# A change to a kernel

A Trainium2 kernel in Tile. Each change is traced through the code before it is run; then its result is given, and at the end why.

## The inputs

From the reference program:

~~~python
D_MODEL = 2048
BATCH = 1
SEQ = 256
DEPTH = 1
DEC_BATCH = 1
DEC_SEQ = 64
PAST_LEN = 256
CHUNK = 64
Q_BLOCK = 128
SB_HEAD_DIM = 128
SB_HEADS = D_MODEL // 256
SB_WIDTH = SB_HEADS * SB_HEAD_DIM
SGU_GROUP_DIM = 128
SGU_GROUPS = D_MODEL // 256
SGU_WIDTH = SGU_GROUPS * SGU_GROUP_DIM
SGU_LEN = 128
D_FF = -(-8 * D_MODEL // (3 * 256)) * 256
IN_COLS = 3 * SB_WIDTH + 2 * SGU_WIDTH + 2 * D_MODEL
EPS = 1e-6
kernel_name = "stickbreak_sgu_hybrid_stream_step"
_drawn_inputs = setup_inputs
def setup_inputs(seed: int = 0) -> dict:
    key = jax.random.key(seed)
    ks = jax.random.split(key, 20)
    f32 = jnp.float32
    n = lambda k, shape, s: (jax.random.normal(k, shape, f32) * s)
    return {
        "x_prompt": n(ks[0], (BATCH, SEQ, D_MODEL), 1.0),
        "x_sample": n(ks[1], (DEC_BATCH, DEC_SEQ, D_MODEL), 1.0),
        "cache_k": n(ks[2], (DEPTH, DEC_BATCH, PAST_LEN, SB_HEADS, SB_HEAD_DIM), 1.0),
        "cache_v": n(ks[3], (DEPTH, DEC_BATCH, PAST_LEN, SB_HEADS, SB_HEAD_DIM), 1.0),
        "norm_mix": 1.0 + n(ks[4], (DEPTH, D_MODEL), 0.02),
        "w_in": n(ks[5], (DEPTH, D_MODEL, IN_COLS), D_MODEL ** -0.5),
        "b_gate": n(ks[6], (DEPTH, 2 * D_MODEL), 0.02),
        "sgu_norm": 1.0 + n(ks[7], (DEPTH, SGU_WIDTH), 0.02),
        "w_spatial": n(ks[8], (DEPTH, SGU_GROUPS, SGU_LEN, SGU_LEN), SGU_LEN ** -0.5),
        "b_spatial": 1.0 + n(ks[9], (DEPTH, SGU_GROUPS, SGU_LEN), 0.1),
        "w_branch_a": n(ks[10], (DEPTH, SB_WIDTH, D_MODEL), SB_WIDTH ** -0.5),
        "w_branch_b": n(ks[11], (DEPTH, SGU_WIDTH, D_MODEL), SGU_WIDTH ** -0.5),
        "w_out": n(ks[12], (DEPTH, D_MODEL, D_MODEL), D_MODEL ** -0.5),
        "norm_ffn": 1.0 + n(ks[13], (DEPTH, D_MODEL), 0.02),
        "w_gate_up": n(ks[14], (DEPTH, D_MODEL, 2 * D_FF), D_MODEL ** -0.5),
        "w_down": n(ks[15], (DEPTH, D_FF, D_MODEL), D_FF ** -0.5),
        "norm_final": 1.0 + n(ks[16], (D_MODEL,), 0.02),
    }
def setup_inputs(seed=0):
    import zlib
    import numpy as np
    out = dict(_drawn_inputs(seed))
    spreads = {}
    factors = {'norm_mix': 2.743, 'b_gate': 8.0, 'sgu_norm': 2.84, 'norm_ffn': 4.174, 'norm_final': 2.903}
    for name, (base, spread) in spreads.items():
        noise = np.random.default_rng([zlib.crc32(name.encode()), seed]).standard_normal(out[name].shape)
        drawn = base * np.exp(spread * noise) if base else spread * noise
        out[name] = __import__('jax').numpy.asarray(drawn.astype(out[name].dtype))
    for name, factor in factors.items():
        out[name] = (out[name] * factor).astype(out[name].dtype)
    return out
~~~

## The kernel

This version passes the check below.

~~~python
from contextlib import ExitStack
import concourse.bass as bass
import concourse.tile as tile
from concourse import mybir
from concourse.bass_isa import ReduceOp
from concourse.masks import make_identity
from concourse._compat import with_exitstack
F32 = mybir.dt.float32
F32R = mybir.dt.float32r
U16 = mybir.dt.uint16
AF = mybir.ActivationFunctionType
ALU = mybir.AluOpType
P = 128
TP = 256
TS = 64
T = TP + TS
D = 2048
KD = D // P
H = 8
HALF = 8
FF = 5632
KF = FF // P
SLICES = ((0, 16), (16, 16), (32, 12))
PAST = 256
EPS = 1e-6
NEG = -1.0e30
QSCALE = 128.0 ** -0.5
WARM = 8
@with_exitstack
def stream_step(ctx: ExitStack, tc: tile.TileContext, xT, w_in, w_a, w_b, w_out, w_gu, w_down,
                gains, ws_t, bs, ck_t, cv, y_t, k_t, v_t, sv_t):
    nc = tc.nc
    pool = lambda name, bufs=1, **kw: ctx.enter_context(tc.tile_pool(name=name, bufs=bufs, **kw))
    const = pool("const")
    wraw = pool("wraw", 3)
    wsplit = pool("wsplit", 4)
    big = pool("big")
    tmp = pool("tmp", 2)
    psum = pool("psum", space=bass.MemoryType.PSUM)
    def acc():
        return psum.tile([P, 512], F32, tag="acc", bufs=3, name="acc")
    def aux():
        return psum.tile([P, 512], F32, tag="aux", bufs=4, name="aux")
    def aux1():
        return psum.tile([P, 512], F32, tag="aux1", bufs=1, name="aux1")
    state = {"tick": 0, "n": 0, "more": None}
    later: dict[int, list] = {}
    def at(tick, fn, *a):
        assert tick > state["tick"], (tick, state["tick"])
        later.setdefault(tick, []).append((fn, a))
    def tick():
        state["tick"] += 1
        for fn, a in later.pop(state["tick"], ()):
            fn(*a)
    def halved(raw, n):
        wh = wsplit.tile([P, HALF * P], F32R, tag="wh", name="wh")
        wl = wsplit.tile([P, HALF * P], F32R, tag="wl", name="wl")
        nc.scalar.copy(out=wh[:, : n * P], in_=raw[:, : n * P])
        nc.vector.tensor_tensor(out=wl[:, : n * P], in0=raw[:, : n * P],
                                in1=wh[:, : n * P].bitcast(F32), op=ALU.subtract)
        return wh, wl
    def weights(src, n):
        state["n"] += 1
        if state["more"] is not None and state["n"] > 3 and state["n"] % 2 == 0:
            raw = state["more"].tile([P, HALF * P], F32, tag="raw2", bufs=3, name="raw2")
        else:
            raw = wraw.tile([P, HALF * P], F32, tag="raw", name="raw")
        nc.sync.dma_start(out=raw[:, : n * P], in_=src)
        return halved(raw, n)
    def product(ps, w, j, x, first, last):
        wh, wl = w
        a, b = wh[:, j * P : (j + 1) * P], wl[:, j * P : (j + 1) * P]
        nc.tensor.matmul(ps[:, :T], a, x[0], start=first, stop=False)
        nc.tensor.matmul(ps[:, :T], a, x[1], start=False, stop=False)
        nc.tensor.matmul(ps[:, :T], b, x[0], start=False, stop=last)
    def block(src, act):
        ps = acc()
        nk = len(act)
        for k0 in range(0, nk, HALF):
            n = min(HALF, nk - k0)
            w = weights(src[:, k0 * P : (k0 + n) * P], n)
            for j in range(n):
                product(ps, w, j, act[k0 + j], k0 + j == 0, k0 + j == nk - 1)
            tick()
        return ps[:, :T]
    def slot(tag):
        return big.tile([P, T], F32R, tag=tag, bufs=32, name=tag)
    def pair(name, shape=(2, T), dt=F32):
        return big.tile([P, *shape], dt, tag="D", bufs=24, name=name)
    def gained(src, gain):
        hi, lo = slot("A"), slot("A")
        nc.scalar.activation(out=hi, in_=src, func=AF.Copy, scale=gain)
        nc.vector.scalar_tensor_tensor(out=lo, in0=src, scalar=gain, in1=hi.bitcast(F32),
                                       op0=ALU.mult, op1=ALU.subtract)
        return hi, lo
    def t320(tag, bufs=2, dt=F32):
        return tmp.tile([P, T], dt, tag=tag, bufs=bufs, name=tag)
    ones = const.tile([P, P], F32, name="ones")
    nc.gpsimd.memset(ones, 1.0)
    gain = const.tile([P, 88], F32, name="gain")
    nc.scalar.dma_start(out=gain, in_=gains)
    g_mix, g_ffn, g_fin = gain[:, 0:16], gain[:, 16:32], gain[:, 32:48]
    g_sgu, b_gate = gain[:, 48:56], gain[:, 56:88]
    eps_t = const.tile([P, 1], F32, name="eps_t")
    nc.gpsimd.memset(eps_t, EPS)
    warm = const.tile([P, 1], F32, name="warm")
    nc.scalar.activation(out=warm, in_=eps_t, func=AF.Square)
    ident = const.tile([P, P], F32, name="ident")
    make_identity(nc, ident)
    def refine(r, ms, e):
        nc.vector.scalar_tensor_tensor(out=e, in0=ms, scalar=-0.5, in1=r, op0=ALU.mult, op1=ALU.mult)
        nc.vector.tensor_tensor(out=e, in0=e, in1=r, op=ALU.mult)
        nc.vector.scalar_tensor_tensor(out=r, in0=e, scalar=1.5, in1=r, op0=ALU.add, op1=ALU.mult)
    def rms(name, total, width):
        whole = t320("whole", 1)
        nc.gpsimd.partition_all_reduce(whole, total, P, ReduceOp.add)
        r = const.tile([P, T], F32, tag="rms", bufs=2, name=name)
        nc.scalar.activation(out=r, in_=whole, func=AF.Abs_reciprocal_sqrt, bias=eps_t, scale=1.0 / width)
        ms = t320("ev")
        nc.vector.tensor_scalar(out=ms, in0=whole, scalar1=1.0 / width, scalar2=EPS, op0=ALU.mult, op1=ALU.add)
        refine(r, ms, t320("bb"))
        return r
    class Squares:
        def __init__(self, name):
            self.total = const.tile([P, T], F32, tag="total", bufs=2, name=name)
            self.n = 0
        def add(self, src):
            if self.n == 0:
                nc.scalar.activation(out=self.total, in_=src, func=AF.Square)
            else:
                sq = t320("sq", 1)
                nc.scalar.activation(out=sq, in_=src, func=AF.Square)
                nc.vector.tensor_tensor(out=self.total, in0=self.total, in1=sq, op=ALU.add)
            self.n += 1
    got = {}
    attn: dict[int, dict] = {0: {}}
    first = [[acc(), aux(), aux()], [acc(), aux(), aux()]]
    totx = const.tile([P, T], F32, tag="total", bufs=2, name="totx")
    dummy = aux1()
    for _ in range(WARM):
        nc.tensor.matmul(dummy[:, :P], ones, ones, start=True, stop=True)
    xp, xs, squares = {}, [], []
    raw_ctx = ExitStack()
    rpool = raw_ctx.enter_context(tc.tile_pool(name="first", bufs=1))
    def load_x(i, a=0, b=2):
        if i not in xp:
            xp[i] = pair("x")
        nc.sync.dma_start(out=xp[i][:, a:b, :], in_=xT[:, 2 * i + a : 2 * i + b, :])
    def load_w(b0, nb, c, n):
        raw = rpool.tile([P, HALF * P], F32, tag="raw1", bufs=9, name="raw1")
        nc.sync.dma_start(out=raw[:, : nb * n * P].rearrange("p (b k) -> p b k", b=nb),
                          in_=w_in[b0 : b0 + nb, :, c * P : (c + n) * P].rearrange("b p k -> p b k"))
        return raw
    def square(i):
        if i == 0:
            squares.append(pair("sqx"))
            nc.scalar.activation(out=squares[0], in_=xp[0], func=AF.Square)
        else:
            t = pair("xx")
            nc.scalar.activation(out=t, in_=xp[i], func=AF.Square)
            nc.vector.tensor_tensor(out=squares[0], in0=squares[0], in1=t, op=ALU.add)
    tiles = [(0, 1, 0, 2), (1, 1, 0, 2), (H, 2, 0, 2), (2 * H, 2, 0, 2)]
    tiles += [(b * H, 2, 2, 2) for b in range(3)]
    tiles += [(b * H, 2, c, 4) for c in (4, 8, 12) for b in range(3)]
    behind = {1: ((0, 1, 2),), 2: ((1,),), 5: ((2,),), 6: ((3,),), 7: ((4,),), 8: ((5,),), 9: ((6,),), 10: ((7,),)}
    done_squares = {4: (0,), 7: (1, 2), 8: (3,), 10: (4,), 11: (5,), 12: (6, 7)}
    with tc.manual_schedule(engines={mybir.EngineType.SP}):
        load_x(0, 0, 1)
        for i, (b0, nb, c, n) in enumerate(tiles):
            raw = load_w(b0, nb, c, n)
            for more in behind.get(i, ()):
                load_x(*more)
            if i == len(tiles) - 1:
                for name, src in (("ck", ck_t[:, 0 : 2 * PAST]), ("cv", cv[:, :, 0 : 2 * P])):
                    attn[0][name] = t = pair(name, (2, PAST))
                    nc.sync.dma_start(out=t if name == "cv" else t.rearrange("p h t -> p (h t)"), in_=src)
            if i == 0:
                xs.append(gained(xp[0][:, 0, :], g_mix[:, 0:1]))
                lead = halved(raw, n)
                continue
            w = halved(raw, nb * n)
            for m in range(len(xs), c + n):
                xs.append(gained(xp[m // 2][:, m % 2, :], g_mix[:, m : m + 1]))
            if c + n == KD and b0 == 0:
                nc.vector.tensor_tensor(out=totx, in0=squares[0][:, 0, :], in1=squares[0][:, 1, :], op=ALU.add)
                got["rx"] = rms("rx", totx, D)
            if i == 1:
                for j in range(n):
                    for h, a in enumerate((lead, w)):
                        product(first[h][0], a, j, xs[j], j == 0, False)
                continue
            for b in range(nb):
                for j in range(n):
                    product(first[(b0 + b) % H][(b0 + b) // H], w, n * b + j, xs[c + j], c + j == 0, c + j == KD - 1)
            for m in done_squares.get(i, ()):
                square(m)
    raw_ctx.close()
    def gated(t):
        nc.vector.tensor_copy(t, got["rx"][:, 0:1])
    att_ctx = ExitStack()
    apool = att_ctx.enter_context(tc.tile_pool(name="attn", bufs=1))
    state["more"] = apool
    mask = apool.tile([P, 4, P], F32, name="mask")
    nc.gpsimd.memset(mask, 0.0)
    for i in (0, 2, 3):
        nc.gpsimd.affine_select(out=mask[:, i, :], in_=mask[:, i, :], pattern=[[-1, P]], base=0,
                                channel_multiplier=1, compare_op=ALU.is_gt, fill=NEG)
    nc.gpsimd.memset(mask[64:128, 3, 0:64], NEG)
    NA = 9 * P
    SEGMENTS = ((0, 128), (128, 384), (384, 512), (512, 768), (768, 1152))
    def att_load(p):
        s = attn[p]
        s["ck"] = pair("ck", (2, PAST))
        nc.gpsimd.dma_start(out=s["ck"].rearrange("p h t -> p (h t)"),
                            in_=ck_t[:, 2 * p * PAST : (2 * p + 2) * PAST])
        s["cv"] = pair("cv", (2, 2 * P))
        nc.gpsimd.dma_start(out=s["cv"], in_=cv[:, :, 2 * p * P : (2 * p + 2) * P])
    wst = apool.tile([P, H, P], F32, name="wst")
    bsb = apool.tile([P, H, P], F32, name="bsb")
    wd = apool.tile([P, H // 2, P], F32, name="wd")
    def mix_load():
        nc.gpsimd.dma_start(out=wst.rearrange("p g t -> p (g t)"), in_=ws_t)
        nc.gpsimd.memset(wst[64:128, :, 0:64], 0.0)
        nc.gpsimd.dma_start(out=bsb.rearrange("p g t -> p (g t)"), in_=bs.to_broadcast([P, H * P]))
        nc.gpsimd.memset(wd, 0.0)
        by = ws_t.rearrange("p (a j t) -> p a j t", j=2, t=P)
        for j in range(2):
            nc.gpsimd.dma_start(out=wd[64 * j : 64 * j + 64, :, 64 * j : 64 * j + 64],
                                in_=by[0:64, :, j, 0:64])
    def turn_begin(t2):
        hw = t2.bitcast(U16).rearrange("p j (t w) -> p j t w", w=2)
        flat = pair("flat", (2, 5 * P), U16)
        for i in range(2):
            c = nc.scalar.copy(out=flat[:, i, 0:512].rearrange("p (j t) -> p j t", j=2), in_=hw[:, :, 0:TP, 1 - i])
            if i == 0:
                tc.keep_in_program_order(c)
            nc.scalar.copy(out=flat[:, i, 512:640].rearrange("p (j t) -> p j t", j=2), in_=hw[:, :, TP:T, 1 - i])
        turned = pair("turned", (2, 5, P), U16)
        nc.sync.dma_start_transpose(out=turned.rearrange("p i b d -> p (i b) d"),
                                      in_=flat.rearrange("p i t -> p (i t)"))
        return turned
    def turn_end(turned):
        rows = pair("rows", (5, P))
        hw = rows.rearrange("p b d -> p (b d)").bitcast(U16).rearrange("p (n w) -> p n w", w=2)
        for i in range(2):
            nc.vector.tensor_copy(hw[:, :, 1 - i], turned[:, i].rearrange("p b d -> p (b d)"))
        return rows
    def apart(src, n):
        hi, lo = pair("hi", (2, n), F32R), pair("lo", (2, n), F32R)
        nc.scalar.copy(out=hi, in_=src)
        nc.vector.tensor_tensor(out=lo, in0=src, in1=hi.bitcast(F32), op=ALU.subtract)
        return hi, lo
    def three(ps, a, x, stop):
        nc.tensor.matmul(ps, a[0], x[0], start=True, stop=False)
        nc.tensor.matmul(ps, a[0], x[1], start=False, stop=False)
        nc.tensor.matmul(ps, a[1], x[0], start=False, stop=stop)
    def att_scores(p):
        s = attn[p]
        q, k, ck = s["q"], s["k"], s["ck"]
        zb, zc = [aux(), aux()], aux()
        for j in range(2):
            nc.tensor.matmul(zb[j][:, 0:128], q[:, j, 0:128], k[:, j, 0:128], start=True, stop=True)
            three(zb[j][:, 128:384], [s[n][:, j, :] for n in ("qh", "ql")], [s[n][:, j, :] for n in ("kh", "kl")], True)
        nc.tensor.matmul(zc[:, 256:384], s["qs"], k[:, :, TP:T], start=True, stop=True)
        for j in range(2):
            nc.tensor.matmul(zc[64 * j : 64 * j + 64, 0:256], s["qs"][:, 64 * j : 64 * j + 64], ck[:, j, :], start=True, stop=True)
        w = s["w"] = apool.tile([P, NA], F32, tag="w", name="w")
        e = s["e"] = apool.tile([P, NA], F32, tag="e", name="e")
        flat = mask.rearrange("p i t -> p (i t)")
        for j in range(2):
            nc.vector.tensor_tensor(out=w[:, j * 384 : (j + 1) * 384], in0=zb[j][:, 0:384], in1=flat[:, 0:384], op=ALU.add)
        nc.scalar.copy(out=w[:, 768:1024], in_=zc[:, 0:256])
        nc.vector.tensor_tensor(out=w[:, 1024:NA], in0=zc[:, 256:384], in1=flat[:, 384:512], op=ALU.add)
        if p in (0, 3):
            tc.keep_in_program_order(nc.scalar.preload_act_table_set("natural_log_exp_and_others"))
        nc.scalar.activation(out=e, in_=w, func=AF.Abs)
        nc.scalar.activation(out=e, in_=e, func=AF.Exp, scale=-1.0)
        nc.scalar.activation(out=e, in_=e, func=AF.Ln, bias=1.0)
    def att_sums(p):
        s = attn[p]
        w, e = s["w"], s["e"]
        c = s["c"] = apool.tile([P, NA], F32, tag="c", name="c")
        for r in (slice(0, 768), slice(768, NA)):
            nc.vector.scalar_tensor_tensor(out=e[:, r], in0=w[:, r], scalar=0.0, in1=e[:, r], op0=ALU.max, op1=ALU.add)
            for a, b in SEGMENTS:
                if r.start <= a < r.stop:
                    back = slice(b - 1, a - 1 if a else None, -1)
                    nc.vector.tensor_tensor_scan(out=c[:, back], data0=e[:, back], data1=e[:, back],
                                                 initial=0.0, op0=ALU.add, op1=ALU.max)
            nc.vector.tensor_tensor(out=w[:, r], in0=w[:, r], in1=c[:, r], op=ALU.subtract)
    def att_weights(p):
        w = attn[p]["w"]
        tc.keep_in_program_order(nc.scalar.activation(out=w, in_=w, func=AF.Exp))
        att_plane(p, 0)
    def att_plane(p, i):
        s = attn[p]
        hw = s["w"].bitcast(U16).rearrange("p (n w) -> p n w", w=2)
        flat = s["e"].bitcast(U16).rearrange("p (i n) -> p i n", i=2)
        to = s["c"].bitcast(U16).rearrange("p (i n) -> p i n", i=2)
        tc.keep_in_program_order(nc.scalar.copy(out=flat[:, i, :], in_=hw[:, :, 1 - i]))
        nc.sync.dma_start_transpose(out=to[:, i, :].rearrange("p (b q) -> p b q", q=P), in_=flat[:, i, :])
    def att_join(p):
        s = attn[p]
        hw = s["w"].bitcast(U16).rearrange("p (n w) -> p n w", w=2)
        to = s["c"].bitcast(U16).rearrange("p (i n) -> p i n", i=2)
        for i in range(2):
            nc.vector.tensor_copy(hw[:, :, 1 - i], to[:, i, :])
        s["vn"] = turn_end(s["turned"])
        s["w0"] = apart(s["w"][:, 0:768].rearrange("p (j t) -> p j t", j=2)[:, :, 0:256], 256)
        s["v0"] = apart(s["vn"][:, 0:4, :].rearrange("p (j i) d -> p j i d", j=2)[:, :, 0, :], 128)
    def att_values(p):
        attn[p]["turned"] = turn_begin(attn[p]["v"])
    def att_out(p):
        s = attn[p]
        wt, vn, cvt = s["w"].rearrange("p (b q) -> p b q", q=P), s["vn"], s["cv"].rearrange("p i (h d) -> p i h d", h=2)
        so, po = aux(), aux()
        nc.tensor.matmul(so[:, 0:P], vn[:, 4, :], wt[:, 8, :], start=True, stop=True, skip_group_check=True)
        for j in range(2):
            for i in range(2):
                nc.tensor.matmul(so[:, 64 * j : 64 * j + 64], cvt[:, i, j, :], wt[:, 6 + i, 64 * j : 64 * j + 64],
                                 start=False, stop=True, skip_group_check=True)
        for j in range(2):
            three(po[:, j * 256 : (j + 1) * 256], [t[:, j, :] for t in s["v0"]],
                  [t[:, j, :] for t in s["w0"]], False)
            nc.tensor.matmul(po[:, j * 256 + 128 : (j + 1) * 256], vn[:, 2 * j + 1, :],
                             wt[:, 3 * j + 2, :], start=False, stop=True)
        hi, lo = pair("ah", dt=F32R), pair("al", dt=F32R)
        for src, r in ((so[:, 0:P], slice(TP, T)), (po, slice(0, TP))):
            v = src.rearrange("p (j t) -> p j t", j=2)
            nc.scalar.copy(out=hi[:, :, r], in_=v)
            nc.vector.tensor_tensor(out=lo[:, :, r], in0=v, in1=hi[:, :, r].bitcast(F32), op=ALU.subtract)
        for j in range(2):
            aT.append((hi[:, j, :], lo[:, j, :]))
        attn.pop(p)
    aT: list = []
    def head_out(name, ps, h):
        s = attn[h // 2]
        if h % 2 == 0:
            s[name] = pair(name)
        o = s[name][:, h % 2, :]
        if name == "q":
            nc.vector.scalar_tensor_tensor(out=o, in0=ps, scalar=QSCALE, in1=got["rx"],
                                           op0=ALU.mult, op1=ALU.mult)
            if h % 2:
                s["qh"], s["ql"] = apart(s["q"][:, :, 128:256], 128)
                s["kh"], s["kl"] = apart(s["k"][:, :, 0:256], 256)
                s["qs"] = tmp.tile([P, P], F32, tag="qs", bufs=1, name="qs")
                nc.scalar.copy(out=s["qs"].rearrange("p (j t) -> p j t", j=2), in_=s["q"][:, :, TP:T])
        else:
            nc.vector.tensor_tensor(out=o, in0=ps, in1=got["rx"], op=ALU.mult)
            nc.gpsimd.dma_start(out=(k_t if name == "k" else v_t)[h], in_=o)
    def attend(p, now):
        at(now + 1, att_scores, p)
        at(now + 3, att_sums, p)
        at(now + 4, att_values, p)
        at(now + 8, att_weights, p)
        at(now + 10, att_plane, p, 1)
        at(now + 11, att_join, p)
        at(now + 12, att_out, p)
    for name, b in (("k", 1), ("q", 0), ("v", 2)):
        for h in range(2):
            head_out(name, first[h][b][:, :T], h)
    at(state["tick"] + 4, mix_load)
    attend(0, state["tick"] + 1)
    for h in range(2, H):
        if h % 2 == 0:
            attn[h // 2] = {}
            at(state["tick"] + 4, att_load, h // 2)
        for name, b in (("k", 1), ("q", 0), ("v", 2)):
            head_out(name, block(w_in[b * H + h], xs), h)
        if h % 2:
            attend(h // 2, state["tick"])
    sq = Squares("sq_v")
    vs, us = [], []
    def half(tiles, g, name):
        if g % 2 == 0:
            tiles.append(pair(name))
        return tiles[g // 2][:, g % 2, :]
    for g in range(H):
        ps = block(w_in[4 * H + g], xs)
        t = t320("ev")
        nc.vector.tensor_tensor(out=t, in0=ps, in1=got["rx"], op=ALU.mult)
        v = half(vs, g, "vs")
        nc.scalar.activation(out=v, in_=t, func=AF.Gelu_apprx_tanh)
        sq.add(v)
    bT: list = []
    turns = {}
    def sgu_norm():
        got["rv"] = rms("rv", sq.total, H * P)
    def sgu_turn(p):
        for j in range(2):
            g, v = 2 * p + j, vs[p][:, j, :]
            nc.vector.scalar_tensor_tensor(out=v, in0=v, scalar=g_sgu[:, g : g + 1], in1=got["rv"],
                                           op0=ALU.mult, op1=ALU.mult)
            nc.gpsimd.dma_start(out=sv_t[g], in_=v[:, TP:T])
        turns[p] = turn_begin(vs[p])
    def sgu_join(p):
        turns[p] = turn_end(turns[p])
    def sgu_mix(p):
        vn = turns.pop(p)
        pg, pd = aux(), aux()
        for j in range(2):
            for c in range(2):
                at0 = (2 * j + c) * P
                nc.tensor.matmul(pg[:, at0 : at0 + P], vn[:, 2 * j + c, :], wst[:, 2 * p + j, :], start=True, stop=True)
        nc.tensor.matmul(pd[:, 0:P], vn[:, 4, :], wd[:, p, :], start=True, stop=True)
        b, u = pair("mix"), us[p]
        bias = bsb[:, 2 * p : 2 * p + 2, :]
        for c in range(2):
            nc.vector.tensor_tensor(out=b[:, :, c * P : (c + 1) * P],
                                    in0=pg.rearrange("p (j c t) -> p j c t", j=2, c=2)[:, :, c, :],
                                    in1=bias, op=ALU.add)
        nc.vector.tensor_tensor(out=b[:, :, TP:T], in0=pd[:, 0:P].rearrange("p (j t) -> p j t", j=2),
                                in1=bias[:, :, 0:TS], op=ALU.add)
        nc.vector.tensor_tensor(out=b, in0=b, in1=u, op=ALU.mult)
        hi, lo = pair("bh", dt=F32R), pair("bl", dt=F32R)
        nc.scalar.copy(out=hi, in_=b)
        nc.vector.tensor_tensor(out=lo, in0=b, in1=hi.bitcast(F32), op=ALU.subtract)
        for j in range(2):
            bT.append((hi[:, j, :], lo[:, j, :]))
    base = state["tick"]
    at(base + 1, sgu_norm)
    for p in range(H // 2):
        at(base + 3 + 4 * p, sgu_turn, p)
        at(base + 5 + 4 * p, sgu_join, p)
        at(base + 6 + 4 * p, sgu_mix, p)
    for g in range(H):
        ps = block(w_in[3 * H + g], xs)
        t = t320("ev")
        nc.vector.tensor_tensor(out=t, in0=ps, in1=got["rx"], op=ALU.mult)
        nc.scalar.activation(out=half(us, g, "us"), in_=t, func=AF.Gelu_apprx_tanh)
    mctx = ExitStack()
    merged = []
    for m in range(KD):
        gate = []
        for i in range(2):
            ps = block(w_in[5 * H + i * KD + m], xs)
            t = t320("ev")
            nc.vector.tensor_tensor(out=t, in0=ps, in1=got["rx"], op=ALU.mult)
            gt = t320(f"gate{i}", 1)
            nc.scalar.activation(out=gt, in_=t, func=AF.Sigmoid, bias=b_gate[:, i * KD + m : i * KD + m + 1])
            gate.append(gt)
        if m == 0:
            state["more"] = None
            att_ctx.close()
            mpool = mctx.enter_context(tc.tile_pool(name="merged", bufs=1))
        ps = block(w_a[m], aT)
        t = t320("mg", 1)
        nc.vector.tensor_tensor(out=t, in0=ps, in1=gate[0], op=ALU.mult)
        ps = block(w_b[m], bT)
        nc.vector.tensor_tensor(out=gate[1], in0=ps, in1=gate[1], op=ALU.mult)
        nc.vector.tensor_tensor(out=t, in0=t, in1=gate[1], op=ALU.add)
        hi = mpool.tile([P, T], F32R, tag="C", bufs=32, name="mh")
        lo = mpool.tile([P, T], F32R, tag="C", bufs=32, name="ml")
        nc.scalar.copy(out=hi, in_=t)
        nc.vector.tensor_tensor(out=lo, in0=t, in1=hi.bitcast(F32), op=ALU.subtract)
        merged.append((hi, lo))
    hs, ypair, hg = [], [], []
    sq = Squares("sq_h")
    for m in range(KD):
        x = t320("xr")
        if m < 2:
            gated(x[:, 0:1])
        nc.gpsimd.dma_start(out=x, in_=xT[:, m, :])
        ps = block(w_out[m], merged)
        hs.append(half(ypair, m, "h"))
        nc.vector.tensor_tensor(out=hs[m], in0=ps, in1=x, op=ALU.add)
        hg.append(gained(hs[m], g_ffn[:, m : m + 1]))
        sq.add(hs[m])
    mctx.close()
    at(state["tick"] + 1, lambda: got.update(rh=rms("rh", sq.total, D)))
    sqf = Squares("sq_f")
    CUT = 192
    CUTS = {"a": slice(0, CUT), "b": slice(CUT, T)}
    late = {}
    def finish(pg, pu):
        t = t320("ev")
        nc.vector.tensor_tensor(out=t, in0=pg, in1=got["rh"], op=ALU.mult)
        nc.scalar.activation(out=t, in_=t, func=AF.Silu)
        u = t320("bb")
        nc.vector.tensor_tensor(out=u, in0=pu, in1=got["rh"], op=ALU.mult)
        nc.vector.tensor_tensor(out=u, in0=u, in1=t, op=ALU.mult)
        a = pair("act", dt=F32R)
        nc.scalar.copy(out=a[:, 0, :], in_=u)
        nc.vector.tensor_tensor(out=a[:, 1, :], in0=u, in1=a[:, 0, :].bitcast(F32), op=ALU.subtract)
        return a
    def gain(m, half):
        r = CUTS[half]
        nc.scalar.activation(out=hs[m][:, r], in_=hs[m][:, r], func=AF.Copy, scale=g_fin[:, m : m + 1])
    def square(m, half, scaled=True):
        r = CUTS[half]
        sq = kept.tile([P, r.stop - r.start], F32, tag=f"sq{half}", bufs=2 if half == "a" else LATE, name="sq")
        nc.scalar.activation(out=sq, in_=hs[m][:, r], func=AF.Square)
        if scaled:
            gain(m, half)
        return sq
    def add(sq, half):
        r = CUTS[half]
        nc.vector.tensor_tensor(out=sqf.total[:, r], in0=sqf.total[:, r], in1=sq, op=ALU.add)
    def both(m, half, ps):
        r = CUTS[half]
        n = r.stop - r.start
        for i in range(2):
            nc.vector.tensor_tensor(out=hs[m][:, r], in0=ps[:, i * n : (i + 1) * n], in1=hs[m][:, r], op=ALU.add)
    def part(ps, half, wh, k, j, first, last):
        r = CUTS[half]
        n = r.stop - r.start
        nc.tensor.matmul(ps[:, : 2 * n].rearrange("p (i t) -> p i t", i=2), wh[:, j * P : (j + 1) * P],
                         act[k][:, :, r], start=first, stop=last)
    def early(m, src):
        low, top = acc(), acc()
        late[m] = []
        for k0 in range(0, n, HALF):
            c = min(HALF, n - k0)
            raw = wraw.tile([P, HALF * P], F32, tag="raw", name="raw")
            nc.sync.dma_start(out=raw[:, : c * P], in_=src[:, k0 * P : (k0 + c) * P])
            wh = kept.tile([P, c * P], F32R, tag=f"wh{k0}", bufs=LATE, name="wh")
            wl = wsplit.tile([P, HALF * P], F32R, tag="wl", name="wl")
            nc.scalar.copy(out=wh, in_=raw[:, : c * P])
            nc.vector.tensor_tensor(out=wl[:, : c * P], in0=raw[:, : c * P], in1=wh.bitcast(F32), op=ALU.subtract)
            for j in range(c):
                k = k0 + j
                nc.tensor.matmul(low[:, :T], wl[:, j * P : (j + 1) * P], act[k][:, 0, :], start=k == 0, stop=k == n - 1)
            for j in range(c):
                k = k0 + j
                part(top, "a", wh, k, j, k == 0, k == n - 1)
                late[m].append((wh, k, j))
            tick()
        nc.vector.tensor_tensor(out=hs[m], in0=low[:, :T], in1=hs[m], op=ALU.add)
        return top
    def rest(m, ps, a, b):
        for wh, k, j in late[m][a:b]:
            part(ps, "b", wh, k, j, k == 0, k == n - 1)
    LATE = 6
    kept = pool("kept")
    for s0, n in SLICES:
        act = []
        for j in range(s0, s0 + n):
            pg = block(w_gu[j], hg)
            pu = block(w_gu[KF + j], hg)
            act.append(finish(pg, pu))
        halves = [(t[:, 0, :], t[:, 1, :]) for t in act]
        final = s0 + n == KF
        for m in range(KD - LATE if final else KD):
            ps = block(w_down[m][:, s0 * P : (s0 + n) * P], halves)
            nc.vector.tensor_tensor(out=hs[m], in0=ps, in1=hs[m], op=ALU.add)
            if not final:
                continue
            if m == 0:
                nc.scalar.activation(out=warm, in_=hs[m][:, 0:1], func=AF.Abs_reciprocal_sqrt, bias=eps_t, scale=0.0)
            sqf.add(hs[m])
            if m == 0:
                nc.vector.tensor_scalar(out=sqf.total, in0=sqf.total, scalar1=EPS * D / P, scalar2=None, op0=ALU.add)
            nc.vector.tensor_scalar(out=hs[m], in0=hs[m], scalar1=g_fin[:, m : m + 1], scalar2=None, op0=ALU.mult)
    for m in range(KD - LATE, KD):
        top = early(m, w_down[m][:, s0 * P : (s0 + n) * P])
        if m < KD - 1:
            both(m, "a", top)
            add(square(m, "a"), "a")
    idle = aux1()
    def spin(c):
        for _ in range(c):
            nc.tensor.matmul(idle[:, :P], ones, ones, start=True, stop=True)
    def one(ps, c, t, start=True, stop=True):
        nc.tensor.matmul(ps[:, c : c + 1], t, ones[:, 0:1], start=start, stop=stop, skip_group_check=True)
    def root(ps, w):
        r, e = (const.tile([P, w], F32, name=f"{x}{w}") for x in "re")
        nc.scalar.activation(out=r, in_=ps[:, 0:w], func=AF.Abs_reciprocal_sqrt, scale=1.0 / D)
        nc.vector.scalar_tensor_tensor(out=e, in0=ps[:, 0:w], scalar=-0.5 / D, in1=r, op0=ALU.mult, op1=ALU.mult)
        nc.vector.tensor_tensor(out=e, in0=e, in1=r, op=ALU.mult)
        nc.vector.scalar_tensor_tensor(out=r, in0=e, scalar=1.5, in1=r, op0=ALU.add, op1=ALU.mult)
        return r
    def store(p, half, rf, queue=nc.sync):
        r = CUTS[half]
        c = r.stop - r.start
        y = ypair[p][:, :, r]
        nc.vector.tensor_tensor(out=y, in0=y, in1=rf[:, None, :c].to_broadcast([P, 2, c]), op=ALU.mult)
        queue.dma_start(out=y_t[:, 2 * p : 2 * p + 2, r], in_=y)
    bank = {}
    def turn(i, a=0, b=None):
        if a == 0:
            bank[i] = aux()
        rest(KD - LATE + i, bank[i], a, n if b is None else b)
    def take(i):
        both(KD - LATE + i, "b", bank[i])
        if i < LATE - 1:
            return square(KD - LATE + i, "b")
    with tc.manual_schedule(engines={mybir.EngineType.PE, mybir.EngineType.DVE, mybir.EngineType.Activation,
                                     mybir.EngineType.SP}):
        turn(0)
        turn(1, 0, 3)
        both(KD - 1, "a", top)
        add(square(KD - 1, "a"), "a")
        sums = acc()
        one(sums, 0, sqf.total[:, 0:P])
        one(sums, 1, sqf.total[:, CUT - P : CUT])
        turn(1, 3)
        both(KD - LATE, "b", bank[0])
        r = root(sums, 2)
        sq0 = square(KD - LATE, "b")
        ra = acc()
        nc.tensor.matmul(ra[:, 0:P], r[:, 0:1].to_broadcast([P, P]), ident, start=True, stop=True)
        nc.tensor.matmul(ra[:, P:CUT], r[:, 1:2].to_broadcast([P, P]), ident[:, 2 * P - CUT : P], start=True, stop=True)
        sq1 = take(1)
        for i in range(2, LATE):
            turn(i)
        store(0, "a", ra)
        add(sq0, "b")
        store(1, "a", ra)
        sq2 = take(2)
        add(sq1, "b")
        store(2, "a", ra)
        sq3 = take(3)
        store(3, "a", ra)
        add(sq2, "b")
        sq4 = take(4)
        store(4, "a", ra)
        take(5)
        sums = acc()
        one(sums, 0, sqf.total[:, CUT:T], True, False)
        one(sums, 0, sq3, False, False)
        one(sums, 0, sq4, False, False)
        sq5 = square(KD - 1, "b", False)
        one(sums, 0, sq5, False, True)
        spin(3)
        store(5, "a", ra)
        store(6, "a", ra)
        r = root(sums, 1)
        gain(KD - 1, "b")
        rb = acc()
        nc.tensor.matmul(rb[:, 0:P], r[:, 0:1].to_broadcast([P, P]), ident, start=True, stop=True)
        for p in range(KD // 2):
            store(p, "b", rb, (nc.sync, nc.scalar)[p % 2])
            if p == 1:
                store(7, "a", ra)
def _blocks(w):
    k, c = w.shape
    return w.reshape(k // P, P, c // P, P).transpose(2, 1, 0, 3).reshape(c // P, P, k)
def _columns(v):
    return v.reshape(-1, P).T
def kernel(**inputs):
    import numpy as np
    import concourse.bacc as bacc
    from concourse.bass_utils import run_bass_kernel_spmd
    a = {k: np.asarray(v) for k, v in inputs.items()}
    x = np.concatenate([a["x_prompt"][0], a["x_sample"][0]], axis=0)
    arrays = {
        "xT": x.T.reshape(KD, P, T).transpose(1, 0, 2),
        "w_in": _blocks(a["w_in"][0]),
        "w_a": _blocks(a["w_branch_a"][0]),
        "w_b": _blocks(a["w_branch_b"][0]),
        "w_out": _blocks(a["w_out"][0]),
        "w_gu": _blocks(a["w_gate_up"][0]),
        "w_down": _blocks(a["w_down"][0]),
        "gains": np.concatenate([_columns(a[n].reshape(-1)) for n in
                                 ("norm_mix", "norm_ffn", "norm_final", "sgu_norm", "b_gate")], axis=1),
        "ws_t": a["w_spatial"][0].transpose(2, 0, 1).reshape(P, H * P),
        "bs": a["b_spatial"][0].reshape(1, H * P),
        "ck_t": a["cache_k"][0, 0].transpose(2, 1, 0).reshape(P, H * PAST),
        "cv": a["cache_v"][0, 0].reshape(2, P, H * P).transpose(1, 0, 2),
    }
    arrays = {n: np.ascontiguousarray(v) for n, v in arrays.items()}
    outs = {"y_t": (P, KD, T), "k_t": (H, P, T), "v_t": (H, P, T), "sv_t": (H, P, TS)}
    nc = bacc.Bacc("TRN2", target_bir_lowering=False, num_devices=1)
    args = [nc.dram_tensor(n, v.shape, F32, kind="ExternalInput").ap() for n, v in arrays.items()]
    args += [nc.dram_tensor(n, s, F32, kind="ExternalOutput").ap() for n, s in outs.items()]
    with tile.TileContext(nc) as tc:
        stream_step(tc, *args)
    r = run_bass_kernel_spmd(nc, [arrays], core_ids=[0]).results[0]
    def rows(t):
        return np.ascontiguousarray(t.transpose(2, 0, 1))
    y, k, v, sv = rows(r["y_t"].transpose(1, 0, 2)), rows(r["k_t"]), rows(r["v_t"]), rows(r["sv_t"])
    return (
        y[:TP].reshape(1, TP, D), y[TP:].reshape(1, TS, D),
        k[:TP].reshape(1, 1, TP, H, P), v[:TP].reshape(1, 1, TP, H, P),
        k[TP:].reshape(1, 1, TS, H, P), v[TP:].reshape(1, 1, TS, H, P),
        sv.reshape(1, 1, TS, H * P),
    )
~~~

## The check

Each version is built for the chip and then run in the instruction-level simulator with its race detector on. The run must end, and the outputs must be finite and agree with the reference within bounds. A version can fail by a data race, a semaphore race, a deadlock, NaN or inf, wrong values, a read of memory that it has not written, or a refusal by the build. The simulator fills memory that was never written with NaN and refuses most reads of bytes that still belong to an earlier tile. Tile gives a tile its slot at its first write; tiles of one tag take their slots in the order in which the code first writes them, while other ready work may be reordered; a deadlock over slots is found when the kernel is built. The race detector takes semaphore waits and drains, with what follows from them, as order. Queue order serves between TensorE's matmuls and transposes, except in the row-tile case below; on another engine it does not order a compute instruction's write after an earlier compute instruction's read, whatever the distance. It also counts as data races, when nothing orders them, two engines on one PSUM bank and 32-partition quadrant, reads included; two matmuls from different row tiles of one tiling mode into one bank and quadrant; and two Pool instructions in which different Q7 cores both read or both write the same 16 partitions, the cores being counted from each operand's start partition. A wait on an engine's compute instruction covers its earlier compute instructions. Most reads of SBUF or PSUM bytes last written under another tensor's name are refused, padding included.

## Change 1, to the kernel above

~~~diff
--- before.py
+++ after.py
@@ -83,16 +83,16 @@
                 product(ps, w, j, act[k0 + j], k0 + j == 0, k0 + j == nk - 1)
             tick()
         return ps[:, :T]
-    def slot(tag):
-        return big.tile([P, T], F32R, tag=tag, bufs=32, name=tag)
     def pair(name, shape=(2, T), dt=F32):
         return big.tile([P, *shape], dt, tag="D", bufs=24, name=name)
-    def gained(src, gain):
-        hi, lo = slot("A"), slot("A")
+    def gained(src, gain, pieces=((0, T, T),)):
+        both = big.tile([P, 2 * T], F32R, tag="A", bufs=16, name="A")
+        hi = both[:, 0:T]
         nc.scalar.activation(out=hi, in_=src, func=AF.Copy, scale=gain)
-        nc.vector.scalar_tensor_tensor(out=lo, in0=src, scalar=gain, in1=hi.bitcast(F32),
-                                       op0=ALU.mult, op1=ALU.subtract)
-        return hi, lo
+        for a, b, to in pieces:
+            nc.vector.scalar_tensor_tensor(out=both[:, to : to + b - a], in0=src[:, a:b], scalar=gain,
+                                           in1=hi[:, a:b].bitcast(F32), op0=ALU.mult, op1=ALU.subtract)
+        return hi, both[:, T : 2 * T], both
     def t320(tag, bufs=2, dt=F32):
         return tmp.tile([P, T], dt, tag=tag, bufs=bufs, name=tag)
     ones = const.tile([P, P], F32, name="ones")
@@ -465,7 +465,7 @@
         ps = block(w_out[m], merged)
         hs.append(half(ypair, m, "h"))
         nc.vector.tensor_tensor(out=hs[m], in0=ps, in1=x, op=ALU.add)
-        hg.append(gained(hs[m], g_ffn[:, m : m + 1]))
+        hg.append(gained(hs[m], g_ffn[:, m : m + 1], ((TP, T, T), (0, TP, T + TS))))
         sq.add(hs[m])
     mctx.close()
     at(state["tick"] + 1, lambda: got.update(rh=rms("rh", sq.total, D)))
@@ -473,17 +473,76 @@
     CUT = 192
     CUTS = {"a": slice(0, CUT), "b": slice(CUT, T)}
     late = {}
-    def finish(pg, pu):
-        t = t320("ev")
-        nc.vector.tensor_tensor(out=t, in0=pg, in1=got["rh"], op=ALU.mult)
+    fctx = ExitStack()
+    fpool = fctx.enter_context(tc.tile_pool(name="ffn", bufs=1))
+    count = [0]
+    def quad(b0, main, done):
+        lows = []
+        for c in range(0, KD, 2):
+            raw = wraw.tile([P, HALF * P], F32, tag="raw", name="raw")
+            nc.sync.dma_start(out=raw.rearrange("p (b k) -> p b k", b=4),
+                              in_=w_gu[b0 : b0 + 4, :, c * P : (c + 2) * P].rearrange("b p k -> p b k"))
+            wh = wsplit.tile([P, HALF * P], F32R, tag="wh", name="wh")
+            if count[0] % 9 < 4:
+                wl = wsplit.tile([P, HALF * P], F32R, tag="wl", name="wl")
+            else:
+                wl = fpool.tile([P, HALF * P], F32R, tag="low", bufs=5, name="low")
+            count[0] += 1
+            nc.scalar.copy(out=wh, in_=raw)
+            nc.vector.tensor_tensor(out=wl, in0=raw, in1=wh.bitcast(F32), op=ALU.subtract)
+            wh = wh.rearrange("p (b k) -> p b k", b=4)
+            lows.append(wl)
+            for j in range(2):
+                k = c + j
+                w, x = wh[:, :, j * P : (j + 1) * P], hg[k][2]
+                for i, at0 in enumerate((0, T + TS, P, T + TS + P, TP)):
+                    nc.tensor.matmul(main[i // 2].rearrange("p (b m) -> p b m", b=4), x[:, at0 : at0 + P], w,
+                                     start=k == 0 and i % 2 == 0, stop=k == KD - 1 and (i % 2 == 1 or i == 4))
+            tick()
+        total = fpool.tile([P, 4, T], F32, tag="sum", bufs=2, name="sum")
+        now = state["tick"]
+        turning = quad_turn(main)
+        for b in range(4):
+            ps = aux1() if b % 2 == 0 else aux()
+            for k in range(KD):
+                at0 = (2 * b + k % 2) * P
+                nc.tensor.matmul(ps[:, :T], lows[k // 2][:, at0 : at0 + P], hg[k][0], start=k == 0, stop=k == KD - 1)
+            nc.scalar.copy(out=total[:, b, :], in_=ps[:, :T])
+            tick()
+        at(now + 5, quad_join, total, *turning)
+        for i in range(2):
+            at(now + 6 + i, done, total, 2 * i)
+        return total
+    def quad_turn(main):
+        flat = fpool.tile([P, 12 * P], F32, tag="flat", name="flat")
+        turned = fpool.tile([P, 2, 12, P], U16, tag="turned", name="turned")
+        planes = flat.bitcast(U16).rearrange("p (i n) -> p i n", i=2)
+        for i in range(2):
+            for c in range(3):
+                hw = main[c].bitcast(U16).rearrange("p (n w) -> p n w", w=2)
+                tc.keep_in_program_order(nc.scalar.copy(out=planes[:, i, c * 512 : (c + 1) * 512], in_=hw[:, :, 1 - i]))
+            nc.scalar.dma_start_transpose(out=turned[:, i], in_=planes[:, i, :])
+        return flat, turned
+    def quad_join(total, flat, turned):
+        rows = flat.bitcast(U16).rearrange("p (b c t w) -> p b c t w", b=4, c=3, w=2)
+        for i in range(2):
+            nc.vector.tensor_copy(rows[:, :, :, :, 1 - i], turned[:, i].rearrange("p (c b) t -> p b c t", c=3))
+        rows = flat.rearrange("p (b t) -> p b t", b=4)
+        nc.vector.tensor_tensor(out=total, in0=rows[:, :, 0:T], in1=total, op=ALU.add)
+        nc.vector.tensor_tensor(out=total[:, :, TP:T], in0=rows[:, :, T : T + TS], in1=total[:, :, TP:T], op=ALU.add)
+    def gate_out(total, b):
+        t = total[:, b : b + 2, :]
+        nc.vector.tensor_tensor(out=t, in0=t, in1=got["rh"][:, None, :].to_broadcast([P, 2, T]), op=ALU.mult)
         nc.scalar.activation(out=t, in_=t, func=AF.Silu)
-        u = t320("bb")
-        nc.vector.tensor_tensor(out=u, in0=pu, in1=got["rh"], op=ALU.mult)
-        nc.vector.tensor_tensor(out=u, in0=u, in1=t, op=ALU.mult)
-        a = pair("act", dt=F32R)
-        nc.scalar.copy(out=a[:, 0, :], in_=u)
-        nc.vector.tensor_tensor(out=a[:, 1, :], in0=u, in1=a[:, 0, :].bitcast(F32), op=ALU.subtract)
-        return a
+    def up_out(gate, total, b):
+        t = total[:, b : b + 2, :]
+        nc.vector.tensor_tensor(out=t, in0=t, in1=got["rh"][:, None, :].to_broadcast([P, 2, T]), op=ALU.mult)
+        nc.vector.tensor_tensor(out=t, in0=t, in1=gate[:, b : b + 2, :], op=ALU.mult)
+        for j in range(2):
+            a = pair("act", dt=F32R)
+            nc.scalar.copy(out=a[:, 0, :], in_=t[:, j, :])
+            nc.vector.tensor_tensor(out=a[:, 1, :], in0=t[:, j, :], in1=a[:, 0, :].bitcast(F32), op=ALU.subtract)
+            act.append(a)
     def gain(m, half):
         r = CUTS[half]
         nc.scalar.activation(out=hs[m][:, r], in_=hs[m][:, r], func=AF.Copy, scale=g_fin[:, m : m + 1])
@@ -532,26 +591,36 @@
         for wh, k, j in late[m][a:b]:
             part(ps, "b", wh, k, j, k == 0, k == n - 1)
     LATE = 6
-    kept = pool("kept")
+    def down_out(m, ps):
+        nc.vector.tensor_tensor(out=hs[m], in0=ps[:, :T], in1=hs[m], op=ALU.add)
+        if s0 + n < KF:
+            return
+        if m == 0:
+            nc.scalar.activation(out=warm, in_=hs[m][:, 0:1], func=AF.Abs_reciprocal_sqrt, bias=eps_t, scale=0.0)
+        sqf.add(hs[m])
+        if m == 0:
+            nc.vector.tensor_scalar(out=sqf.total, in0=sqf.total, scalar1=EPS * D / P, scalar2=None, op0=ALU.add)
+        nc.vector.tensor_scalar(out=hs[m], in0=hs[m], scalar1=g_fin[:, m : m + 1], scalar2=None, op0=ALU.mult)
     for s0, n in SLICES:
         act = []
-        for j in range(s0, s0 + n):
-            pg = block(w_gu[j], hg)
-            pu = block(w_gu[KF + j], hg)
-            act.append(finish(pg, pu))
+        for b0 in range(s0, s0 + n, 4):
+            gate = quad(b0, [acc() for _ in range(3)], gate_out)
+            quad(KF + b0, [aux() for _ in range(3)], lambda total, b, gate=gate: up_out(gate, total, b))
+        final = s0 + n == KF
+        lead = [acc() for _ in range(3)] + [aux() for _ in range(3)]
+        for k0, k1 in ((0, HALF), (HALF, n)):
+            for m, ps in enumerate(lead):
+                w = weights(w_down[m][:, (s0 + k0) * P : (s0 + k1) * P], k1 - k0)
+                for k in range(k0, k1):
+                    product(ps, w, k - k0, (act[k][:, 0, :], act[k][:, 1, :]), k == 0, k == n - 1)
+                if k1 == n:
+                    down_out(m, ps)
+                tick()
         halves = [(t[:, 0, :], t[:, 1, :]) for t in act]
-        final = s0 + n == KF
-        for m in range(KD - LATE if final else KD):
-            ps = block(w_down[m][:, s0 * P : (s0 + n) * P], halves)
-            nc.vector.tensor_tensor(out=hs[m], in0=ps, in1=hs[m], op=ALU.add)
-            if not final:
-                continue
-            if m == 0:
-                nc.scalar.activation(out=warm, in_=hs[m][:, 0:1], func=AF.Abs_reciprocal_sqrt, bias=eps_t, scale=0.0)
-            sqf.add(hs[m])
-            if m == 0:
-                nc.vector.tensor_scalar(out=sqf.total, in0=sqf.total, scalar1=EPS * D / P, scalar2=None, op0=ALU.add)
-            nc.vector.tensor_scalar(out=hs[m], in0=hs[m], scalar1=g_fin[:, m : m + 1], scalar2=None, op0=ALU.mult)
+        for m in range(len(lead), KD - LATE if final else KD):
+            down_out(m, block(w_down[m][:, s0 * P : (s0 + n) * P], halves))
+    fctx.close()
+    kept = pool("kept")
     for m in range(KD - LATE, KD):
         top = early(m, w_down[m][:, s0 * P : (s0 + n) * P])
         if m < KD - 1:
~~~

### Trace

**Step 1. Hunks.**
- `gained`: two [P, T] slots of tag `A` (32 bufs) become one [P, 2T] F32R tile (16 bufs). The low half may be laid out in pieces, and a third value, the whole tile, is returned.
- `hg`: `gained` is called with pieces `((TP, T, T), (0, TP, T + TS))`.
- `finish` goes. `quad`, `quad_turn`, `quad_join`, `gate_out` and `up_out` come, with pool `ffn` (tags `low` 5, `sum` 2, `flat` 1, `turned` 1) and PSUM tags `acc`, `aux`, `aux1`.
- Down projection: six lead accumulators over two halves, `down_out`, and `kept` opened after `fctx.close()`.

**Step 2. Layout of `both`.** For xs the default piece (0,320,320) writes columns 320:640, and `both[:, T : 2 * T]` returns them in order, so `product` still gets `x[0]` and `x[1]`. For hg, (256,320,320) writes 320:384 and (0,256,384) writes 384:640. The tile then holds hi prompt 0:256, hi sample 256:320, lo sample 320:384 and lo prompt 384:640, all written. Does anything still read `hg[k][1]`, now permuted? The only hg readers left are `hg[k][2]` and `hg[k][0]`. Tag `A` has 16 tiles for xs; hg tile 0 is first written in the `w_out` loop, after the last `block(..., xs)`.

**Step 3. Main matmuls.** `at0` takes 0, 384, 128, 512, 256. Bank 0 gets hi[0:128] and lo[0:128]; bank 1 gets hi[128:256] and lo[128:256]; bank 2 gets hi sample in rows 0:64 and lo sample in rows 64:128. Starts fall on i = 0, 2, 4 at k = 0, each in its own bank, so no `first_mm` clears a neighbour's bits. Stops fall on i = 1, 3, 4 at k = 15. The moving operand is [P,4,128], which is 512 fp32 and exactly one bank. Stationary and moving are both F32R tiles written by rounding copies.

The weight DMA reads `w_gu[b0 : b0 + 4, :, c * P : (c + 2) * P]`, giving 4 × 256 columns per partition and filling the 1024-wide tile. The last up quad has b0 = 44 + 40 = 84 and reads blocks 84:88 of 88, in bounds.

**Step 4. Low part.** `at0 = (2 * b + k % 2) * P` matches layout b·256 + (k%2)·128. It multiplies w_lo by hi, giving features on partitions and 320 columns. `total[:, b, :]` is written for all b before `quad_join` reads it.

**Step 5. Turn and join indices.** Each plane has 3·512 = 1536 halfwords, two planes fill `flat` (3072), and `turned[:, i]` has block index c·4+b. `p (c b) t -> p b c t` puts token c·128+t at row column c·128+t of feature block b, and `rows` with 4·3·128·2 = 3072 fits. Columns 256:320 are hi sample and 320:384 lo sample. The join adds 0:320, then `rows[:, :, T : T + TS]` into `total[:, :, TP:T]`: the three products are complete.

Is the halfword read of PSUM legal? The Trainium skill's PSUM page allows ScalarE reads of any dtype at a multiple of the element size, and the outputs are in SBUF. The transposes are 2-byte, on the ACT queue, to SBUF, with plane 1 at byte 3072, a multiple of 32.

Could the join overwrite `flat` while plane 1 is still being read? `rows` for i = 0 names bytes across the whole tile, both planes included, so both transposes are accesses of overlapping bytes and Tile makes the write wait on them. The earlier transposes issued from SP are on another stream; Tile serializes transposing streams.

**Step 6. Ticks.** `now` is taken after eight chunk ticks, and four more follow, so at registration the tick is now+4. Targets now+5, +6, +7 satisfy the assertion. They fire in the next quad's first three chunks, or at lead m = 0, 1, 2 of the first half. `got["rh"]` is set at the first quad's first tick, before any `gate_out`.

Does the lead read acts too early? For n = 16 the last quad supplies acts 12..15, and for n = 12 it supplies 8..11. The first half reads only 0..7. The second half begins after six ticks, when `up_out` has run for b = 0 and 2. `halves` is built later still. The appended list is the current slice's `act`.

**Step 7. Slots, in trace order.**
- `low`/`wl`: eight consecutive counts in a cycle of nine hold at most 4 `wl` and 5 `low`, equal to the bufs. Quad 0 takes 4 and 4; quad 1 takes the fifth `low`, then waits on quad 0's low matmuls, which need none of quad 1's work.
- `flat`/`turned`: one each, released by `quad_join`, written in the code before the next `quad_turn`.
- `sum`: gate and up hold both. The next gate's third tile is first written in its low loop, after `up_out` at its third chunk.
- `aux`: up quad has three mains plus `aux` for b = 1 and 3; the copies in `quad_turn` free the mains and do not depend on those tiles. `aux1` alternates after its copy.
- Lead: 3 `acc` and 3 `aux`, held across both halves. The second half waits on `up_out`, which needs no PSUM.
- `D`: 8 `ypair` plus 16 `act` make 24; a new slice's acts are written after the old slice's down matmuls.

No wait points from an earlier writer to a later one, so program order is a feasible schedule.

**Step 8. Space, in bytes per partition.**
- `wraw` 12288; `wsplit` 32768.
- `big` 16·2560 + 24·2560 = 102400.
- `tmp` 11·1280 + 512 = 14592.
- `const` 512 + 352 + 32 + 32 + 512 + 2560 + 2560 + 4·32 = 6688. The base is 168736.
- `ffn`: 5·4096 + 2·5120 + 6144 + 6144 = 43008.

The sum is 211744 against about 212,800, so about 1,100 remain. `merged` is closed before `ffn` opens. `kept` at 41472 follows `fctx.close()`. The fit is close; the builder's own small constants are not in the printed lines.

**Step 9. Down path.** Lead banks each start at k = 0 and stop at n−1. `down_out` keeps the order m = 0..9 in the final slice, so `sqf` is begun by m = 0 and the `EPS` addition follows it once. `n`, `s0` and `act` keep final values for `early` and `rest`. The `[:, None, :]` broadcast in `gate_out` has shape [P,2,T] on SBUF, and the in-place ranges are identical.

**Step 10. Weighing.** No fault was met in layout, accumulation, ticks or slots. The riskiest new access is the in-place rebuild of `flat` in `quad_join`, closed by the overlap of `rows` with both planes, which the transposes read. The residual risk is the margin of about 1,100 bytes, where a refusal by the build would come first. The forecast is a pass.

Verdict before the run: it passes the check (chance of passing: 80 in 100).

### Result

The version passed the check. It also gave the right result on a Trainium2 chip.

## Why change 1 passed

A near version was refused by the build:

~~~text
AssertionError: matmul: the stationary operand (lhsT) lowers to [[640, 128], [320, 2], [1, 64]], which must be a [K, M] pattern with exactly one free dimension (got 3 dims including the partition dim); slice or rearrange lhsT so its free dims merge (the compiler back end: "RHS AP can only have one free dimension")
  line 768, in kernel: stream_step(tc, *args)
  line 632, in stream_step: wide(b0, pg)
  line 518, in wide: nc.tensor.matmul(ps[2].rearrange("p (b m) -> p b m", b=4), x[:, :, SAMPLE], wh[:, :, r],
~~~

From that version to this one (the hunks that bear on the fault; 2 others are left out):

~~~diff
--- before.py
+++ after.py
@@ -86,11 +86,12 @@
     def pair(name, shape=(2, T), dt=F32):
         return big.tile([P, *shape], dt, tag="D", bufs=24, name=name)
-    def gained(src, gain):
-        both = big.tile([P, 2, T], F32R, tag="A", bufs=16, name="A")
-        hi, lo = both[:, 0, :], both[:, 1, :]
+    def gained(src, gain, pieces=((0, T, T),)):
+        both = big.tile([P, 2 * T], F32R, tag="A", bufs=16, name="A")
+        hi = both[:, 0:T]
         nc.scalar.activation(out=hi, in_=src, func=AF.Copy, scale=gain)
-        nc.vector.scalar_tensor_tensor(out=lo, in0=src, scalar=gain, in1=hi.bitcast(F32),
-                                       op0=ALU.mult, op1=ALU.subtract)
-        return hi, lo, both
+        for a, b, to in pieces:
+            nc.vector.scalar_tensor_tensor(out=both[:, to : to + b - a], in0=src[:, a:b], scalar=gain,
+                                           in1=hi[:, a:b].bitcast(F32), op0=ALU.mult, op1=ALU.subtract)
+        return hi, both[:, T : 2 * T], both
     def t320(tag, bufs=2, dt=F32):
         return tmp.tile([P, T], dt, tag=tag, bufs=bufs, name=tag)
@@ -465,7 +466,8 @@
         hs.append(half(ypair, m, "h"))
         nc.vector.tensor_tensor(out=hs[m], in0=ps, in1=x, op=ALU.add)
-        hg.append(gained(hs[m], g_ffn[:, m : m + 1]))
+        hg.append(gained(hs[m], g_ffn[:, m : m + 1], ((TP, T, T), (0, TP, T + TS))))
         sq.add(hs[m])
     mctx.close()
+    at(state["tick"] + 1, lambda: got.update(rh=rms("rh", sq.total, D)))
     sqf = Squares("sq_f")
     CUT = 192
@@ -499,71 +484,63 @@
                               in_=w_gu[b0 : b0 + 4, :, c * P : (c + 2) * P].rearrange("b p k -> p b k"))
             wh = wsplit.tile([P, HALF * P], F32R, tag="wh", name="wh")
-            if wide_n[0] % 5 < 2:
+            if count[0] % 9 < 4:
                 wl = wsplit.tile([P, HALF * P], F32R, tag="wl", name="wl")
             else:
-                wl = fpool.tile([P, HALF * P], F32R, tag="wl", bufs=6, name="wl")
-            wide_n[0] += 1
+                wl = fpool.tile([P, HALF * P], F32R, tag="low", bufs=5, name="low")
+            count[0] += 1
             nc.scalar.copy(out=wh, in_=raw)
             nc.vector.tensor_tensor(out=wl, in0=raw, in1=wh.bitcast(F32), op=ALU.subtract)
-            wh, wl = (w.rearrange("p (b k) -> p b k", b=4) for w in (wh, wl))
+            wh = wh.rearrange("p (b k) -> p b k", b=4)
             lows.append(wl)
             for j in range(2):
-                k, r = c + j, slice(j * P, (j + 1) * P)
-                x0, x1, x = hg[k]
-                for i in range(2):
-                    t, out = slice(i * P, (i + 1) * P), ps[i].rearrange("p (b m) -> p b m", b=4)
-                    nc.tensor.matmul(out, x0[:, t], wh[:, :, r], start=k == 0, stop=False)
-                    nc.tensor.matmul(out, x1[:, t], wh[:, :, r], start=False, stop=False)
-                    nc.tensor.matmul(out, x0[:, t], wl[:, :, r], start=False, stop=k == KD - 1)
-                nc.tensor.matmul(ps[2].rearrange("p (b m) -> p b m", b=4), x[:, :, SAMPLE], wh[:, :, r],
-                                 start=k == 0, stop=False, skip_group_check=True)
+                k = c + j
+                w, x = wh[:, :, j * P : (j + 1) * P], hg[k][2]
+                for i, at0 in enumerate((0, T + TS, P, T + TS + P, TP)):
+                    nc.tensor.matmul(main[i // 2].rearrange("p (b m) -> p b m", b=4), x[:, at0 : at0 + P], w,
+                                     start=k == 0 and i % 2 == 0, stop=k == KD - 1 and (i % 2 == 1 or i == 4))
             tick()
-        for c in range(0, KD, 2):
-            for j in range(2):
-                nc.tensor.matmul(ps[2][64 * j : 64 * j + 64, :].rearrange("p (b m) -> p b m", b=4),
-                                 hg[c + j][0][:, SAMPLE], lows[c // 2][:, :, j * P : (j + 1) * P],
-                                 start=False, stop=c + 2 == KD, skip_group_check=True)
-    def fold(ps):
-        t = fpool.tile([P, 2 * P], F32, tag="fold", bufs=2, name="fold")
-        for j in range(2):
-            own, other = slice(64 * j, 64 * j + 64), slice(64 - 64 * j, 128 - 64 * j)
-            cols = slice(2 * j * P, 2 * (j + 1) * P)
-            nc.scalar.copy(out=t[own, :], in_=ps[other, cols])
-            nc.vector.tensor_tensor(out=t[own, :], in0=ps[own, cols], in1=t[own, :], op=ALU.add)
-        return t
-    NG = 10 * P
-    PARTS = (slice(0, 4 * P), slice(4 * P, 8 * P), slice(8 * P, NG))
-    def gate_out(ps):
-        g = fpool.tile([P, NG], F32, tag="g", name="g")
-        for c, src in enumerate((ps[0], ps[1], fold(ps[2]))):
-            nc.scalar.activation(out=g[:, PARTS[c]], in_=src, func=AF.Silu, scale=rcol[:, c : c + 1])
-        return g
-    def up_out(ps, g):
-        for c, src in enumerate((ps[0], ps[1], fold(ps[2]))):
-            nc.vector.scalar_tensor_tensor(out=g[:, PARTS[c]], in0=src, scalar=rcol[:, c : c + 1], in1=g[:, PARTS[c]],
-                                           op0=ALU.mult, op1=ALU.mult)
-    def act_turn(g):
-        flat = fpool.tile([P, NG], F32, tag="flat", name="flat")
-        turned = fpool.tile([P, 2, 10, P], U16, tag="turned", name="turned")
+        total = fpool.tile([P, 4, T], F32, tag="sum", bufs=2, name="sum")
+        now = state["tick"]
+        turning = quad_turn(main)
+        for b in range(4):
+            ps = aux1() if b % 2 == 0 else aux()
+            for k in range(KD):
+                at0 = (2 * b + k % 2) * P
+                nc.tensor.matmul(ps[:, :T], lows[k // 2][:, at0 : at0 + P], hg[k][0], start=k == 0, stop=k == KD - 1)
+            nc.scalar.copy(out=total[:, b, :], in_=ps[:, :T])
+            tick()
+        at(now + 5, quad_join, total, *turning)
+        for i in range(2):
+            at(now + 6 + i, done, total, 2 * i)
+        return total
+    def quad_turn(main):
+        flat = fpool.tile([P, 12 * P], F32, tag="flat", name="flat")
+        turned = fpool.tile([P, 2, 12, P], U16, tag="turned", name="turned")
         planes = flat.bitcast(U16).rearrange("p (i n) -> p i n", i=2)
-        hw = g.bitcast(U16).rearrange("p (n w) -> p n w", w=2)
         for i in range(2):
-            for r in PARTS:
-                tc.keep_in_program_order(nc.scalar.copy(out=planes[:, i, r], in_=hw[:, r, 1 - i]))
+            for c in range(3):
+                hw = main[c].bitcast(U16).rearrange("p (n w) -> p n w", w=2)
+                tc.keep_in_program_order(nc.scalar.copy(out=planes[:, i, c * 512 : (c + 1) * 512], in_=hw[:, :, 1 - i]))
             nc.scalar.dma_start_transpose(out=turned[:, i], in_=planes[:, i, :])
         return flat, turned
-    def act_join(flat, turned):
-        rows = flat.bitcast(U16).rearrange("p (b t w) -> p b t w", b=4, w=2)
+    def quad_join(total, flat, turned):
+        rows = flat.bitcast(U16).rearrange("p (b c t w) -> p b c t w", b=4, c=3, w=2)
         for i in range(2):
-            for c in range(2):
-                nc.vector.tensor_copy(rows[:, :, c * P : (c + 1) * P, 1 - i], turned[:, i, 4 * c : 4 * c + 4, :])
-            for f in range(2):
-                nc.vector.tensor_copy(rows[:, 2 * f : 2 * f + 2, SAMPLE, 1 - i],
-                                      turned[:, i, 8:10, f * TS : (f + 1) * TS])
+            nc.vector.tensor_copy(rows[:, :, :, :, 1 - i], turned[:, i].rearrange("p (c b) t -> p b c t", c=3))
         rows = flat.rearrange("p (b t) -> p b t", b=4)
-        for b in range(4):
+        nc.vector.tensor_tensor(out=total, in0=rows[:, :, 0:T], in1=total, op=ALU.add)
+        nc.vector.tensor_tensor(out=total[:, :, TP:T], in0=rows[:, :, T : T + TS], in1=total[:, :, TP:T], op=ALU.add)
+    def gate_out(total, b):
+        t = total[:, b : b + 2, :]
+        nc.vector.tensor_tensor(out=t, in0=t, in1=got["rh"][:, None, :].to_broadcast([P, 2, T]), op=ALU.mult)
+        nc.scalar.activation(out=t, in_=t, func=AF.Silu)
+    def up_out(gate, total, b):
+        t = total[:, b : b + 2, :]
+        nc.vector.tensor_tensor(out=t, in0=t, in1=got["rh"][:, None, :].to_broadcast([P, 2, T]), op=ALU.mult)
+        nc.vector.tensor_tensor(out=t, in0=t, in1=gate[:, b : b + 2, :], op=ALU.mult)
+        for j in range(2):
             a = pair("act", dt=F32R)
-            nc.scalar.copy(out=a[:, 0, :], in_=rows[:, b, :])
-            nc.vector.tensor_tensor(out=a[:, 1, :], in0=rows[:, b, :], in1=a[:, 0, :].bitcast(F32), op=ALU.subtract)
+            nc.scalar.copy(out=a[:, 0, :], in_=t[:, j, :])
+            nc.vector.tensor_tensor(out=a[:, 1, :], in0=t[:, j, :], in1=a[:, 0, :].bitcast(F32), op=ALU.subtract)
             act.append(a)
     def gain(m, half):
~~~

The most breakable access is the sample matmul: at `at0` = 256, `x[:, at0 : at0 + P]` is the stationary operand and must hold 64 hi and 64 lo sample columns.

In the near version `both` was `[P, 2, T]` and lhsT was `x[:, :, SAMPLE]`. It lowered to `[[640, 128], [320, 2], [1, 64]]`: hi at 256:320 and lo at 576:640, two runs 320 apart that cannot merge. The message states the rule: lhsT is a [K, M] pattern with exactly one free dimension.

Here `gained` takes `pieces`, and hg passes `((TP, T, T), (0, TP, T + TS))`. Lo sample goes to 320:384, directly after hi sample at 256:320, and lo prompt goes to 384:640. Columns 256:384 are then one unit-step run of 128. The other starts, 0, 128, 384 and 512, are unit-step runs too.

The permutation harms no other reader: hg is used only through `hg[k][2]` and `hg[k][0]`, while xs keeps the default piece and its ordered `both[:, T : 2 * T]`. After the turn, hi sample sits in row columns 256:320 and lo sample in 320:384, and `quad_join` adds the latter into `total[:, :, TP:T]`.

The pass confirms the arrangement as a whole; the near run isolates the operand rule, and its later code was not run.

The trace in hindsight. The forecast was right. Step 2 decided it by laying out hi sample at 256:320 and lo sample at 320:384, and step 3 took 256 as a start; neither asked whether lhsT has one free dimension, so the rule that refused the near version was never tested. One phrase of step 3 is false: the low columns of the stationary tile are not written by a copy but by `nc.vector.scalar_tensor_tensor` with a subtract; only the high columns and `wh` come from copies. The forecast did not turn on it, since the tile is F32R either way. The space sum recounts to 211744 bytes with about 1,100 left. The pass settles the doubt about the builder's unprinted constants in step 8: the version fits. Step 7's slot order held in the build.

To carry over. When a matmul's stationary operand is cut from a combined hi/lo tile, lower the slice by hand and check that its free dimensions merge into one. If the tile was permuted to achieve that, check every other reader of it.
